# Moving the last chunk of memory-attention query projections into the steps of the memory attention

A Trainium2 kernel in raw Bass, reviewed for correctness before it was run.

## The reference

~~~python
import jax, jax.numpy as jnp
from jax import lax
import numpy as np
import math
D_MODEL = 1024
BATCH = 1
SEQ = 512
DEPTH = 1
HEAD_DIM = 64
N_FOX_HEADS = 8
N_SB_HEADS = 8
FOX_WIDTH = N_FOX_HEADS * HEAD_DIM
SB_WIDTH = N_SB_HEADS * HEAD_DIM
MIX_WIDTH = FOX_WIDTH + SB_WIDTH
IN_COLS = 3 * FOX_WIDTH + 3 * SB_WIDTH + N_FOX_HEADS
Q_BLOCK = 128
N_MEM = 256
N_MEM_HEADS = 4
MEM_HEAD_DIM = D_MODEL // N_MEM_HEADS
D_FF = ((8 * D_MODEL // 3 + 255) // 256) * 256
CONV_WIDTH = 3
EPS = 1e-6
def _rmsnorm(x, g):
    xf = x.astype(jnp.float32)
    y = xf * lax.rsqrt(jnp.mean(xf * xf, axis=-1, keepdims=True) + EPS)
    return (y * g.astype(jnp.float32)).astype(x.dtype)
def _heads(t, n):
    b, s, w = t.shape
    return t.reshape(b, s, n, w // n).transpose(0, 2, 1, 3)
def _merge(t):
    b, n, s, d = t.shape
    return t.transpose(0, 2, 1, 3).reshape(b, s, n * d)
def _sweep(fn, q, *per_query):
    b, h, s, d = q.shape
    n = s // Q_BLOCK
    qb = q.reshape(b, h, n, Q_BLOCK, d).transpose(2, 0, 1, 3, 4)
    extras = [e.reshape(b, h, n, Q_BLOCK).transpose(2, 0, 1, 3) for e in per_query]
    out = lax.map(lambda a: fn(*a), (jnp.arange(n), qb, *extras))
    return out.transpose(1, 2, 0, 3, 4).reshape(b, h, s, d)
def _fox_attention(q, k, v, log_f):
    s_len = q.shape[2]
    scale = HEAD_DIM ** -0.5
    c = jnp.cumsum(log_f.astype(jnp.float32), axis=-1)
    kpos = jnp.arange(s_len)
    def block(i, qi, ci):
        qpos = i * Q_BLOCK + jnp.arange(Q_BLOCK)
        logits = jnp.einsum('bhqd,bhkd->bhqk', qi, k, preferred_element_type=jnp.float32) * scale
        logits = logits + ci[..., None] - c[:, :, None, :]
        logits = jnp.where(kpos[None, :] <= qpos[:, None], logits, -jnp.inf)
        p = jax.nn.softmax(logits, axis=-1)
        return jnp.einsum('bhqk,bhkd->bhqd', p.astype(v.dtype), v)
    return _sweep(block, q, c)
def _stick_breaking_attention(q, k, v):
    s_len = q.shape[2]
    scale = HEAD_DIM ** -0.5
    kpos = jnp.arange(s_len)
    def block(i, qi):
        qpos = i * Q_BLOCK + jnp.arange(Q_BLOCK)
        z = jnp.einsum('bhqd,bhkd->bhqk', qi, k, preferred_element_type=jnp.float32) * scale
        strict = kpos[None, :] < qpos[:, None]
        log_keep = jnp.where(strict, jax.nn.log_sigmoid(-z), 0.0)
        after = lax.cumsum(log_keep, axis=3, reverse=True) - log_keep
        a = jnp.where(strict, jnp.exp(jax.nn.log_sigmoid(z) + after), 0.0)
        return jnp.einsum('bhqk,bhkd->bhqd', a.astype(v.dtype), v)
    return _sweep(block, q)
def _memory_cross_attention(h, m, w_q, w_kv, w_o):
    q = _heads(jnp.einsum('bsd,dc->bsc', h, w_q), N_MEM_HEADS)
    kv = jnp.einsum('bmd,dc->bmc', m, w_kv)
    k, v = jnp.split(kv, 2, axis=-1)
    k, v = _heads(k, N_MEM_HEADS), _heads(v, N_MEM_HEADS)
    logits = jnp.einsum('bhqd,bhkd->bhqk', q, k, preferred_element_type=jnp.float32) * (MEM_HEAD_DIM ** -0.5)
    p = jax.nn.softmax(logits, axis=-1)
    o = jnp.einsum('bhqk,bhkd->bhqd', p.astype(v.dtype), v)
    return jnp.einsum('bsc,cd->bsd', _merge(o), w_o)
def _causal_dwconv(u, w, b):
    s_len = u.shape[1]
    up = jnp.pad(u, ((0, 0), (CONV_WIDTH - 1, 0), (0, 0)))
    y = b
    for i in range(CONV_WIDTH):
        y = y + up[:, i:i + s_len] * w[i]
    return y
def first_inputs(seed: int = 0) -> dict:
    key = jax.random.key(seed)
    ks = jax.random.split(key, 24)
    f32 = jnp.float32
    def nrm(k, shape, fan_in):
        return jax.random.normal(k, shape, f32) * (fan_in ** -0.5)
    def gain(k, shape):
        return 1.0 + 0.02 * jax.random.normal(k, shape, f32)
    return {
        "x": jax.random.normal(ks[0], (BATCH, SEQ, D_MODEL), f32),
        "mem": jax.random.normal(ks[1], (BATCH, N_MEM, D_MODEL), f32),
        "attn_norm_g": gain(ks[2], (DEPTH, D_MODEL)),
        "w_in": nrm(ks[3], (DEPTH, D_MODEL, IN_COLS), D_MODEL),
        "b_forget": jnp.linspace(1.0, 6.0, N_FOX_HEADS, dtype=f32)[None, :]
                    + 0.1 * jax.random.normal(ks[4], (DEPTH, N_FOX_HEADS), f32),
        "fox_out_g": gain(ks[5], (DEPTH, FOX_WIDTH)),
        "sb_out_g": gain(ks[6], (DEPTH, SB_WIDTH)),
        "w_out": nrm(ks[7], (DEPTH, MIX_WIDTH, D_MODEL), MIX_WIDTH),
        "xattn_norm_g": gain(ks[8], (DEPTH, D_MODEL)),
        "mem_norm_g": gain(ks[9], (DEPTH, D_MODEL)),
        "w_mq": nrm(ks[10], (DEPTH, D_MODEL, D_MODEL), D_MODEL),
        "w_mkv": nrm(ks[11], (DEPTH, D_MODEL, 2 * D_MODEL), D_MODEL),
        "w_mo": nrm(ks[12], (DEPTH, D_MODEL, D_MODEL), D_MODEL),
        "ffn_norm_g": gain(ks[13], (DEPTH, D_MODEL)),
        "w_up": nrm(ks[14], (DEPTH, D_MODEL, 2 * D_FF), D_MODEL),
        "conv_w": nrm(ks[15], (DEPTH, CONV_WIDTH, 2 * D_FF), CONV_WIDTH),
        "conv_b": 0.02 * jax.random.normal(ks[16], (DEPTH, 2 * D_FF), f32),
        "w_down": nrm(ks[17], (DEPTH, D_FF, D_MODEL), D_FF),
        "final_norm_g": gain(ks[18], (D_MODEL,)),
    }
def first_block(x, mem, attn_norm_g, w_in, b_forget, fox_out_g, sb_out_g, w_out,
              xattn_norm_g, mem_norm_g, w_mq, w_mkv, w_mo,
              ffn_norm_g, w_up, conv_w, conv_b, w_down, final_norm_g):
    split_at = np.cumsum([FOX_WIDTH, FOX_WIDTH, FOX_WIDTH, SB_WIDTH, SB_WIDTH, SB_WIDTH]).tolist()
    for l in range(DEPTH):
        h = _rmsnorm(x, attn_norm_g[l])
        proj = jnp.einsum('bsd,dc->bsc', h, w_in[l])
        fq, fk, fv, sq, sk, sv, f_logit = jnp.split(proj, split_at, axis=-1)
        log_f = jax.nn.log_sigmoid(f_logit.astype(jnp.float32) + b_forget[l].astype(jnp.float32))
        log_f = log_f.transpose(0, 2, 1)
        fox_o = _merge(_fox_attention(_heads(fq, N_FOX_HEADS), _heads(fk, N_FOX_HEADS),
                                      _heads(fv, N_FOX_HEADS), log_f))
        sb_o = _merge(_stick_breaking_attention(_heads(sq, N_SB_HEADS), _heads(sk, N_SB_HEADS),
                                                _heads(sv, N_SB_HEADS)))
        mixed = jnp.concatenate([_rmsnorm(fox_o, fox_out_g[l]), _rmsnorm(sb_o, sb_out_g[l])], axis=-1)
        x = x + jnp.einsum('bsc,cd->bsd', mixed, w_out[l])
        h = _rmsnorm(x, xattn_norm_g[l])
        m = _rmsnorm(mem, mem_norm_g[l])
        x = x + _memory_cross_attention(h, m, w_mq[l], w_mkv[l], w_mo[l])
        h = _rmsnorm(x, ffn_norm_g[l])
        u = jnp.einsum('bsd,df->bsf', h, w_up[l])
        u = _causal_dwconv(u, conv_w[l], conv_b[l])
        gate, val = jnp.split(u, 2, axis=-1)
        x = x + jnp.einsum('bsf,fd->bsd', jax.nn.silu(gate) * val, w_down[l])
    return _rmsnorm(x, final_norm_g)
DEPTH_2 = 2
CHUNK = 64
N_A = DEPTH_2 // 2
N_B = DEPTH_2 - N_A
GMLP_BLOCK = 128
GATE_DIM = 2 * D_MODEL
A_GROUPS = 8
A_GROUP_DIM = GATE_DIM // A_GROUPS
B_HEADS = 8
QK_NOPE = 128
QK_ROPE = 64
V_HEAD = 128
Q_LORA = 384
KV_LORA = 256
ROPE_THETA = 10000.0
D_FF_2 = 4 * D_MODEL
def rmsnorm(x, g):
    xf = x.astype(jnp.float32)
    y = xf * lax.rsqrt(jnp.mean(xf * xf, axis=-1, keepdims=True) + EPS)
    return (y * g.astype(jnp.float32)).astype(x.dtype)
def layernorm(x, g, b):
    xf = x.astype(jnp.float32)
    mu = jnp.mean(xf, axis=-1, keepdims=True)
    var = jnp.mean(jnp.square(xf - mu), axis=-1, keepdims=True)
    y = (xf - mu) * lax.rsqrt(var + EPS)
    return (y * g.astype(jnp.float32) + b.astype(jnp.float32)).astype(x.dtype)
def rope_angles(positions):
    inv_freq = ROPE_THETA ** (-jnp.arange(0, QK_ROPE, 2, dtype=jnp.float32) / QK_ROPE)
    return positions.astype(jnp.float32)[..., None] * inv_freq
def apply_rope(x, ang):
    xf = x.astype(jnp.float32)
    x1, x2 = jnp.split(xf, 2, axis=-1)
    c, s = jnp.cos(ang), jnp.sin(ang)
    return jnp.concatenate([x1 * c - x2 * s, x2 * c + x1 * s], axis=-1).astype(x.dtype)
def chunk_mask(q_idx, k_idx):
    return (k_idx[None, :] // CHUNK) <= (q_idx[:, None] // CHUNK)
def gmlp_mixer(hn, w_in, ln_g, ln_b, w_s, b_s, w_out):
    B, S, _ = hn.shape
    z = jax.nn.gelu(hn @ w_in, approximate=False)
    u, v = jnp.split(z, 2, axis=-1)
    v = layernorm(v, ln_g, ln_b)
    nb = S // GMLP_BLOCK
    vb = v.reshape(B, nb, GMLP_BLOCK, A_GROUPS, A_GROUP_DIM)
    idx = jnp.arange(GMLP_BLOCK)
    ws = jnp.where(chunk_mask(idx, idx)[None], w_s, jnp.zeros_like(w_s))
    sv = jnp.einsum('gij,bnjgc->bnigc', ws, vb) + b_s.T[None, None, :, :, None]
    return (u * sv.reshape(B, S, GATE_DIM)) @ w_out
def shared_latent_kv(h, positions, src_g, w_kv_a, kv_a_g, w_kv_b):
    B, S, _ = h.shape
    hn = rmsnorm(h, src_g)
    ckv = hn @ w_kv_a
    c_kv, k_pe = ckv[..., :KV_LORA], ckv[..., KV_LORA:]
    c_kv = rmsnorm(c_kv, kv_a_g)
    kv = (c_kv @ w_kv_b).reshape(B, S, B_HEADS, QK_NOPE + V_HEAD)
    k_nope, v = kv[..., :QK_NOPE], kv[..., QK_NOPE:]
    k_pe = apply_rope(k_pe, rope_angles(positions))
    return k_nope, k_pe, v
def chunk_causal_mla_attention(q_nope, q_pe, k_nope, k_pe, v):
    B, S, H, _ = q_nope.shape
    nb = S // Q_BLOCK
    qn = q_nope.reshape(B, nb, Q_BLOCK, H, QK_NOPE).transpose(1, 0, 2, 3, 4)
    qp = q_pe.reshape(B, nb, Q_BLOCK, H, QK_ROPE).transpose(1, 0, 2, 3, 4)
    k_idx = jnp.arange(S)
    scale = (QK_NOPE + QK_ROPE) ** -0.5
    def one_block(args):
        qn_b, qp_b, i = args
        s = (jnp.einsum('bqhd,bkhd->bhqk', qn_b, k_nope).astype(jnp.float32)
             + jnp.einsum('bqhd,bkd->bhqk', qp_b, k_pe).astype(jnp.float32)) * scale
        q_idx = i * Q_BLOCK + jnp.arange(Q_BLOCK)
        s = jnp.where(chunk_mask(q_idx, k_idx)[None, None], s, jnp.finfo(jnp.float32).min)
        p = jax.nn.softmax(s, axis=-1).astype(v.dtype)
        return jnp.einsum('bhqk,bkhd->bqhd', p, v)
    out = lax.map(one_block, (qn, qp, jnp.arange(nb)))
    return out.transpose(1, 0, 2, 3, 4).reshape(B, S, H, V_HEAD)
def mla_mixer(hn, kv, positions, w_q_a, q_g, w_q_b, w_o):
    B, S, _ = hn.shape
    k_nope, k_pe, v = kv
    cq = rmsnorm(hn @ w_q_a, q_g)
    q = (cq @ w_q_b).reshape(B, S, B_HEADS, QK_NOPE + QK_ROPE)
    q_nope = q[..., :QK_NOPE]
    q_pe = apply_rope(q[..., QK_NOPE:], rope_angles(positions)[:, :, None, :])
    o = chunk_causal_mla_attention(q_nope, q_pe, k_nope, k_pe, v)
    return o.reshape(B, S, B_HEADS * V_HEAD) @ w_o
def sq_relu_mlp(hn, w1, w2):
    return jnp.square(jax.nn.relu(hn @ w1)) @ w2
def second_inputs(seed: int = 0) -> dict:
    key = jax.random.key(seed)
    ks = jax.random.split(key, 24)
    def nrm(k, shape, fan_in, mult=1.0):
        return jax.random.normal(k, shape, jnp.float32) * (mult * fan_in ** -0.5)
    def gain(k, shape):
        return 1.0 + 0.05 * jax.random.normal(k, shape, jnp.float32)
    x = jax.random.normal(ks[0], (BATCH, SEQ, D_MODEL), jnp.float32)
    offset = jax.random.randint(ks[1], (BATCH, 1), 0, 4096, dtype=jnp.int32)
    positions = offset + jnp.arange(SEQ, dtype=jnp.int32)[None, :]
    return {
        "x": x,
        "positions": positions,
        "norm_mix_g": gain(ks[2], (DEPTH_2, D_MODEL)),
        "norm_mlp_g": gain(ks[3], (DEPTH_2, D_MODEL)),
        "a_w_in": nrm(ks[4], (N_A, D_MODEL, 2 * GATE_DIM), D_MODEL),
        "a_ln_v_g": gain(ks[5], (N_A, GATE_DIM)),
        "a_ln_v_b": 0.02 * jax.random.normal(ks[6], (N_A, GATE_DIM), jnp.float32),
        "a_w_s": nrm(ks[7], (N_A, A_GROUPS, GMLP_BLOCK, GMLP_BLOCK), GMLP_BLOCK, 0.5),
        "a_b_s": 1.0 + 0.1 * jax.random.normal(ks[8], (N_A, A_GROUPS, GMLP_BLOCK), jnp.float32),
        "a_w_out": nrm(ks[9], (N_A, GATE_DIM, D_MODEL), GATE_DIM),
        "b_w_q_a": nrm(ks[10], (N_B, D_MODEL, Q_LORA), D_MODEL),
        "b_q_norm_g": gain(ks[11], (N_B, Q_LORA)),
        "b_w_q_b": nrm(ks[12], (N_B, Q_LORA, B_HEADS * (QK_NOPE + QK_ROPE)), Q_LORA),
        "b_w_o": nrm(ks[13], (N_B, B_HEADS * V_HEAD, D_MODEL), B_HEADS * V_HEAD),
        "kv_src_norm_g": gain(ks[14], (D_MODEL,)),
        "kv_w_a": nrm(ks[15], (D_MODEL, KV_LORA + QK_ROPE), D_MODEL),
        "kv_a_norm_g": gain(ks[16], (KV_LORA,)),
        "kv_w_b": nrm(ks[17], (KV_LORA, B_HEADS * (QK_NOPE + V_HEAD)), KV_LORA),
        "mlp_w1": nrm(ks[18], (DEPTH_2, D_MODEL, D_FF_2), D_MODEL),
        "mlp_w2": nrm(ks[19], (DEPTH_2, D_FF_2, D_MODEL), D_FF_2, 0.5),
        "final_norm_g": gain(ks[20], (D_MODEL,)),
    }
def second_block(x, positions, norm_mix_g, norm_mlp_g, a_w_in, a_ln_v_g, a_ln_v_b, a_w_s,
              a_b_s, a_w_out, b_w_q_a, b_q_norm_g, b_w_q_b, b_w_o, kv_src_norm_g, kv_w_a,
              kv_a_norm_g, kv_w_b, mlp_w1, mlp_w2, final_norm_g):
    h = x
    kv = None
    for l in range(DEPTH_2):
        hn = rmsnorm(h, norm_mix_g[l])
        if l < N_A:
            h = h + gmlp_mixer(hn, a_w_in[l], a_ln_v_g[l], a_ln_v_b[l], a_w_s[l],
                               a_b_s[l], a_w_out[l])
        else:
            j = l - N_A
            h = h + mla_mixer(hn, kv, positions, b_w_q_a[j], b_q_norm_g[j], b_w_q_b[j], b_w_o[j])
        h = h + sq_relu_mlp(rmsnorm(h, norm_mlp_g[l]), mlp_w1[l], mlp_w2[l])
        if l == N_A - 1:
            kv = shared_latent_kv(h, positions, kv_src_norm_g, kv_w_a, kv_a_norm_g, kv_w_b)
    return rmsnorm(h, final_norm_g)
def setup_inputs(seed=0):
    out = dict(first_inputs(seed))
    for name, value in second_inputs(seed + 1).items():
        if name != "x":
            out[name + "_2"] = value
    return out
def reference(
    x, mem, attn_norm_g, w_in, b_forget, fox_out_g, sb_out_g, w_out, xattn_norm_g, mem_norm_g,
    w_mq, w_mkv, w_mo, ffn_norm_g, w_up, conv_w, conv_b, w_down, final_norm_g, positions_2,
    norm_mix_g_2, norm_mlp_g_2, a_w_in_2, a_ln_v_g_2, a_ln_v_b_2, a_w_s_2, a_b_s_2, a_w_out_2,
    b_w_q_a_2, b_q_norm_g_2, b_w_q_b_2, b_w_o_2, kv_src_norm_g_2, kv_w_a_2, kv_a_norm_g_2,
    kv_w_b_2, mlp_w1_2, mlp_w2_2, final_norm_g_2,
):
    x = first_block(
        x, mem, attn_norm_g, w_in, b_forget, fox_out_g, sb_out_g, w_out, xattn_norm_g,
        mem_norm_g, w_mq, w_mkv, w_mo, ffn_norm_g, w_up, conv_w, conv_b, w_down, final_norm_g,
    )
    return second_block(
        x, positions_2, norm_mix_g_2, norm_mlp_g_2, a_w_in_2, a_ln_v_g_2, a_ln_v_b_2, a_w_s_2,
        a_b_s_2, a_w_out_2, b_w_q_a_2, b_q_norm_g_2, b_w_q_b_2, b_w_o_2, kv_src_norm_g_2,
        kv_w_a_2, kv_a_norm_g_2, kv_w_b_2, mlp_w1_2, mlp_w2_2, final_norm_g_2,
    )
_drawn_inputs = setup_inputs
def setup_inputs(seed=0):
    import zlib
    import numpy as np
    out = dict(_drawn_inputs(seed))
    spreads = {}
    factors = {'fox_out_g': 4.748,
     'sb_out_g': 4.637,
     'xattn_norm_g': 8.0,
     'mem_norm_g': 8.0,
     'ffn_norm_g': 4.35,
     'conv_b': 4.477,
     'a_ln_v_g_2': 4.817,
     'a_ln_v_b_2': 8.0,
     'b_q_norm_g_2': 8.0,
     'kv_src_norm_g_2': 4.44,
     'kv_a_norm_g_2': 3.653}
    for name, (base, spread) in spreads.items():
        noise = np.random.default_rng([zlib.crc32(name.encode()), seed]).standard_normal(out[name].shape)
        drawn = base * np.exp(spread * noise) if base else spread * noise
        out[name] = __import__('jax').numpy.asarray(drawn.astype(out[name].dtype))
    for name, factor in factors.items():
        out[name] = (out[name] * factor).astype(out[name].dtype)
    return out
~~~

## The kernel before

This version passed the check below.

Parts that the change does not touch are left out, as marked.

~~~python
from contextlib import ExitStack
import numpy as np
import concourse.bass as bass
from concourse import mybir
F32 = mybir.dt.float32
F32R = mybir.dt.float32r
I32 = mybir.dt.int32
ALU = mybir.AluOpType
ACT = mybir.ActivationFunctionType
AX = mybir.AxisListType
P = 128
S = 512
D = 1024
KT = D // P
TT = S // P
NMEM = 256
MT = NMEM // P
HEADS = 8
HD = 64
MEM_HEADS = 4
D_FF = 2816
GATE = 2048
D_FF_2 = 4096
Q_LORA, KV_LORA = 384, 256
NOPE, ROPE, VH = 128, 64, 128
MLA_HEADS = 8
EPS = 1e-6
MASKED = -1.5 * 2.0 ** 127
LARGEST = float(np.finfo(np.float32).max)
CONSTANTS = 10
SLOT = 2048
COLS = 256
PIECES = 2
GATE_CHUNK = 2
MLP_TILES, MLP_PIECES = 110, 85
GATE_PAIRS = 8
GATE_TILES, GATE_PIECES = 8 * GATE_PAIRS // 2, 7 * GATE_PAIRS + 4 * GATE_PAIRS // 2
VECTORS = [
# ... lines 39 to 44 left out
COLUMN = {}
# ... lines 46 to 50 left out
NVEC = _at
# ... lines 52 to 54 left out
def weight_stream(w):
# ... lines 56 to 60 left out
    def rows(name, granule):
# ... lines 62 to 64 left out
        return SLOT, KT, parts, 0
    def quarter(name, granule, half, tiles=4):
        v = w[name].rearrange("(k p) n -> p k n", p=P)
        def parts(raw):
# ... lines 69 to 118 left out
def build(nc, w, out):
    x_in, mem_in = w["x"], w["mem"]
    freq = nc.inline_tensor(np.tile((np.float32(10000.0) ** (-np.arange(0, ROPE, 2, dtype=np.float32)
                                    / np.float32(ROPE))).astype(np.float32), 4).reshape(P, 1), name="inv_freq")
    with ExitStack() as ctx:
        def sb(name, shape, dt=F32):
            return ctx.enter_context(nc.sbuf_tensor(name, shape, dt))
        def sem(name):
            return ctx.enter_context(nc.semaphore(name))
# ... lines 128 to 213 left out
        bank = [ctx.enter_context(nc.psum_tensor(f"bank{i}", [P, S], F32)) for i in range(8)]
        tile_bank, s_bank, pt_bank, o_bank = bank[0:4], bank[4:6], bank[6], bank[7]
        col_bank, stat_bank, f_bank = pt_bank, o_bank, s_bank[1]
        x_bank = [s_bank[1], pt_bank, o_bank, s_bank[0]]
# ... lines 218 to 284 left out
        left_ready = sem("left_ready")
        left_made = sem("left_made")
        kept_full = sem("kept_full")
        kept_taken = sem("kept_taken")
        y_squared = sem("y_squared")
        y_std = sem("y_std")
        y_inv = sem("y_inv")
        y_gained = sem("y_gained")
        h_passed = sem("h_passed")
        gate_loaded = {name: sem(f"gate_loaded_{name}") for name in ("B11", "B21", "B22", "T1", "T2", "T3", "T4")}
        gate_summed = {name: sem(f"gate_summed_{name}") for name in ("T1", "T2", "T3", "T4")}
        gate_left_made = sem("gate_left_made")
        gate_left_hi = sem("gate_left_hi")
        gate_left_ready = sem("gate_left_ready")
        gate_full = sem("gate_full")
        gate_copied = sem("gate_copied")
        gate_read = sem("gate_read")
        tap_made = sem("tap_made")
        rope_copied = sem("rope_copied")
        rope_used = sem("rope_used")
        out_vector = sem("out_vector")
        out_scalar = sem("out_scalar")
        stored = sem("stored")
        def cols_view(t, slot):
            return t[:, slot, :].rearrange("p (k n) -> p k n", n=COLS)
        def rows_view(t, slot):
            return t[:, slot, :].rearrange("p (k n) -> p k n", k=2)
        def quarter_view(t, slot):
            return t[:, slot, :].rearrange("p (k n) -> p k n", k=4)
        def gain(name, i=0):
            c = COLUMN[name] + i
            return vec[:, c:c + 1]
        UNITS = [(h, i) for h in range(8) for i in range(TT)]
        BLOCKS = [(h, i) for i in range(TT) for h in range(HEADS)]
        KEYS_AT = [s for s in range(16) for _ in range(2)]
        SB_VALUES_AT = range(16, 32)
        MEM_VALUES_AT = [s for s in range(10) for _ in range(2)] + list(range(14, 26))
        TURN_AT = (4, 8)
        MIX_AT = range(26, 34)
        MEM_UNITS = [(h, i) for h in range(MEM_HEADS) for i in range(TT)]
        FOX_PIECES, SB_PIECES = (5, 6, 9, 10, 13, 14, 18, 20, 27, 28, 33, 34), (1, 2, 5, 6, 10, 12, 22, 23, 27, 29)
        MEM_PIECES, MLA_PIECES = (2, 3, 14, 15, 18, 19), (4, 8, 14, 15, 22, 23, 30, 31)
        MEM_LOWS = (3, 4, 15, 16, 18, 19)
        GATED_HI = [g_hi[:, 0:4, :], h_hi[:, 0:4, :], h_hi[:, 4:8, :], g_hi[:, 0:4, :]]
        GATED_LO = [g_lo[:, 0:4, :], h_lo[:, 0:4, :], h_lo[:, 4:8, :], g_lo[:, 0:4, :]]
        GROUP = {"fox": HEADS, "sb": HEADS, "mem": 2, "mla": TT}
        KV_AT = (1, 2, 4, 5, 7, 8, 10, 11)
        COMMON_HIGHS = 5
        def head_halves(h):
            if h == 0:
                return (g_hi[:, 0, :], g_lo[:, 0, :]), (g_hi[:, 1, :], g_lo[:, 1, :])
            if h % 2 == 0:
                return (h_hi[:, 0, :], h_lo[:, 0, :]), (h_hi[:, 1, :], h_lo[:, 1, :])
            if h < 4:
                return (g_hi[:, 2, :], g_lo[:, 2, :]), (g_hi[:, 3, :], g_lo[:, 3, :])
            return (h_hi[:, 3, :], h_lo[:, 3, :]), (h_hi[:, 4, :], h_lo[:, 4, :])
        def own_rows(h):
            return slice(ROPE * (h % 2), ROPE * (h % 2) + ROPE)
        def other_rows(h):
            return own_rows(h + 1)
        LAG = 3
        fox_prob = [at(16384, S), at(16896, S), at(18432, S)]
        late_prob = [at(16384, S), at(16896, S), at(18944, S)]
        four_prob_t = {"fox": [at(17408, S), at(17920, S), at(18944, S), at(20992, S)],
                       "sb": [at(17408, S), at(17920, S), at(18944, S), rstd[:, 1, :]]}
        mem_value_halves = [t.rearrange("p (k n) -> p k n", n=D) for t in (mem_value_hi, mem_value_lo)]
        mem_prob_halves = [t.rearrange("p (b k n) -> p b k n", b=2, n=256) for t in (mem_prob_hi, mem_prob_lo)]
        def mem_prob_of(t, u):
            return t[:, u // 2 % 2, :, P * (u % 2):P * (u % 2) + P]
        def prob_t_of(kind, u):
            return four_prob_t[kind][u % 4] if kind in four_prob_t else prob_t[:, u % 2, :]
        def prob_of(kind, u):
            return {"fox": fox_prob, "sb": sb_prob}.get(kind, late_prob)[u % 3]
        def keys(kind, i):
            return NMEM if kind == "mem" else P * (i + 1)
        CHUNKS, ENDS, LOADS, START = [], [], [], []
        passed, loads = 0, [0, 0]
        stream, NOT_SHARED, GATE_AT = weight_stream(w)
        def slot_of(c):
# ... lines 364 to 380 left out
        MLP_AT = (NOT_SHARED, len(CHUNKS))
        MLA_OUT = range(NOT_SHARED + 10, NOT_SHARED + 14)
        SHARED = [c >= NOT_SHARED and c not in MLA_OUT for c in range(len(CHUNKS))]
# ... lines 384 to 402 left out
        GRANULES = D_FF_2 // 512
        LAST = GRANULES - 1
        PRODUCTS = ("P1", "P2", "P6", "P4", "P7", "P5", "P3")
        FORM_OF = {"P1": "B11", "P2": "B21", "P6": "T2", "P4": "T4", "P7": "T3", "P5": "T1", "P3": "B22"}
        LEFT_OF = {"P1": (slice(0, 2), 0), "P2": (slice(2, 4), 0), "P6": (slice(0, 2), 0), "P4": (slice(2, 4), 256),
                   "P7": (slice(0, 2), 256), "P5": (slice(2, 4), 0), "P3": (slice(0, 2), 0)}
        LEFTS_BEFORE = {"P1": 1, "P2": 3, "P6": 5, "P4": 5, "P7": 5, "P5": 6, "P3": 7}
        TURN_JOBS = [(0, 0), (0, 1), (1, 0), (1, 1), (0, 2), (0, 3), (1, 2), (1, 3)]
        KEPT = {"P1": (s_bank[0], s_bank[1]), "P2": (pt_bank, o_bank)}
# ... lines 412 to 464 left out
        GATE_PRODUCTS = ("P5", "P1", "P6", "P7", "P2", "P4", "P3")
        GATE_LEFT = {"P5": "s1", "P1": "a11", "P6": "s2", "P7": "s3", "P2": "a12", "P4": "a22", "P3": "s4"}
# ... lines 467 to 507 left out
        GATE_W = GateBlocks()
        assert GATE_W.tiles == GATE_TILES and len(GATE_W.used_by) == GATE_PIECES and GATE_PIECES % 4 == 0
        READ = {"u2": 1, "u3": 2, "c22": 3, "c21": 4, "c12": 5}
# ... lines 511 to 513 left out
        MLP = [Blocks(m) for m in range(2)]
# ... lines 515 to 631 left out
        def _(pool):
# ... lines 633 to 635 left out
            G = nc.gpsimd
# ... lines 637 to 751 left out
        def _(pe):
            chunk, tile, h_n, g_n, stats = Count(), Count(), Count(), Count(), Count()
            unit, group = Count(), Count()
            def wait_chunk():
                pe.wait_ge(w_split, by_vector(chunk.n + 1))
                if SHARED[chunk.n]:
                    pe.wait_ge(w_split_pool, by_pool(chunk.n + 1))
            def next_bank():
                if tile.n >= 4:
                    pe.wait_ge(tile_taken, tile.n - 3)
                return tile_bank[tile.n % 4]
            def full(last):
                last.then_inc(tile_full, 1)
                tile.n += 1
            def split_sum(dst, stationary, moving, arrive=None, part=None):
                n = len(stationary)
                for k in part or range(n):
# ... lines 769 to 774 left out
                return last
            def h_tiles(n=KT, first=0, cut=slice(0, S)):
                return [(h_hi[:, first + k, cut], h_lo[:, first + k, cut]) for k in range(n)]
            def mem_tiles(cut=slice(0, NMEM)):
                views = [t[:].rearrange("p a b -> p (a b)").rearrange("p (k n) -> p k n", n=NMEM) for t in (g_hi, g_lo)]
                return [(views[0][:, k, cut], views[1][:, k, cut]) for k in range(KT)]
            def w_tiles(n, cut, view=cols_view):
                slot = slot_of(chunk.n)
                return [(view(w_hi, slot)[:, k, cut], view(w_lo, slot)[:, k, cut]) for k in range(n)]
# ... lines 784 to 823 left out
            def by_token(arrive=None, between=lambda: None, at_part=(0, TT - 1)):
                first = tile.n
                for half in range(2):
                    for t in range(TT):
                        token_part(first, half, t, range(4), arrive)
                        if (half, t) == at_part:
                            between()
            def back(granule, tiles=range(KT), in_h=False):
                p = granule % 2
                if tiles[0] == 0:
# ... lines 834 to 867 left out
            def stat(acc, tokens=S, by_col=False, bank=stat_bank):
# ... lines 869 to 879 left out
                stats.n += 1
            def attention(kind, units, scores, values, n_after=lambda s: None, v_tiles=0, late=lambda s: 0):
                n = len(units)
                per = GROUP[kind]
# ... lines 884 to 886 left out
                for s in range(n + lag + 1):
                    if s < n:
                        u = first + s
                        if s == 0 or late(s - 1) != late(s):
                            pe.wait_ge(tile_taken, v_end - v_tiles - late(s))
                        if u >= 2:
                            pe.wait_ge(s_taken, u - 1)
# ... lines 894 to 958 left out
            def turn_mem(n):
                if n == 0:
                    pe.wait_ge(mem_loaded, 16)
                b = next_bank()
                for t in range(MT):
                    last = nc.tensor.transpose(b[:, P * t:P * t + P], mem_stage[:, t, P * n:P * n + P], ident[:])
                full(last)
            def mem_keys(piece):
                j, quarter = piece % 8 // 4, piece % 4
                if piece % 8 == 0:
                    wait_chunk()
                dst = next_bank()[:, 0:NMEM] if quarter == 0 else tile_bank[tile.n % 4][:, 0:NMEM]
                last = split_sum(dst, w_tiles(KT, slice(P * j, P * j + P)), mem_tiles(),
                                 part=range(2 * quarter, 2 * quarter + 2))
                if quarter == 3:
                    full(last)
                if piece % 8 == 7:
                    chunk.n += 1
            def mem_values_of(piece):
                half, granule, tok, k = piece // 16, piece % 16 // 8, piece % 8 // 4, piece % 4
                if piece % 8 == 0:
                    wait_chunk()
                if granule == 0 and k == 0:
                    pe.wait_ge(tile_taken, mem_values_first + 2 * half + tok - 3)
                dst = tile_bank[(mem_values_first + 2 * half + tok) % 4][:]
                a_hi, a_lo = mem_tiles(slice(P * tok, P * tok + P))[4 * granule + k]
                b_hi, b_lo = w_tiles(4, slice(0, 512), quarter_view)[k]
                ends = granule == 1 and k == 3
                nc.tensor.matmul(dst, a_hi, b_hi, start=(granule == 0 and k == 0), stop=False)
                nc.tensor.matmul(dst, a_hi, b_lo, start=False, stop=False)
                last = nc.tensor.matmul(dst, a_lo, b_hi, start=False, stop=ends)
                if ends:
                    full(last)
                if piece % 8 == 7:
                    chunk.n += 1
            def fox_scores(h, i, dst):
                return nc.tensor.matmul(dst, fox_q[0:HD + 1, h, P * i:P * i + P], fox_k[0:HD + 1, h, 0:P * (i + 1)],
# ... lines 996 to 1015 left out
            def first_part(n, k):
# ... lines 1017 to 1023 left out
                stationary = [tuple(quarter_view(v, q // 4)[:, q % 4, cut] for v in (w_hi, w_lo)) for q in range(KT)]
                return split_sum(tile_bank[n][:], stationary, h_tiles(), part=range(k, k + 1))
            turn_x(0)
            turn_x(1)
# ... lines 1028 to 1037 left out
            for pair in ((0, 1), (2, 3)):
                for k in range(4, KT):
                    for n in pair:
                        last = first_part(n, k)
                        if k == KT - 1:
                            full(last)
                    if pair[0] == 2 and k == 5:
                        pe.wait_ge(x_copied, KT)
                        spread(1, stat_bank[:], diag_x)
                        spread(2, col_bank[:, 0:NMEM], diag_mem)
            chunk.n += 2
            h_n.n += KT
            wait_chunk()
            gate = cols_view(w_hi, slot_of(chunk.n))
            for k in range(KT):
                nc.tensor.matmul(f_bank[:], gate[:, k, 0:P], h_hi[:, k, :], start=(k == 0), stop=False)
                last = nc.tensor.matmul(f_bank[:], gate[:, k, 0:P], h_lo[:, k, :], start=False, stop=(k == KT - 1))
            last.then_inc(f_full, 1)
            chunk.n += 1
            for n in range(4):
                by_feature(first=n % 2, tiles=n % 2 + 1, pair=True)
# ... lines 1059 to 1066 left out
            def first_queries(ks):
                if ks[0] == 0:
                    wait_chunk()
                dst = next_bank() if ks[0] == 0 else tile_bank[tile.n % 4]
                last = split_sum(dst[:], w_tiles(KT, slice(0, P)), h_tiles(), part=ks)
                if ks[-1] == KT - 1:
                    full(last)
            def beside_fox(s):
                if s >= len(BLOCKS):
                    n = 2 * (s - len(BLOCKS))
                    first_queries(range(n, n + 2))
                for piece, at_step in enumerate(KEYS_AT):
                    if s == at_step:
                        mem_keys(piece)
                if s in SB_VALUES_AT:
                    piece = s - SB_VALUES_AT[0]
                    ks = range(2 * (piece % 2), 2 * (piece % 2) + 2)
                    token_part(values_first, piece // 8, piece % 8 // 2, ks)
            attention("fox", BLOCKS, fox_scores, features_of(fox_v), beside_fox, v_tiles=4)
            by_feature(first=1)
            mix_sums(squares_fox, 0, 8)
# ... lines 1088 to 1092 left out
            def beside_sb(s):
                for piece, at_step in enumerate(MEM_VALUES_AT):
                    if s == at_step:
                        mem_values_of(piece)
                if s in MIX_AT:
                    of_fox(0, s - MIX_AT[0])
            def of_fox(half, piece):
                n, ks = piece // 2, range(2 * (piece % 2), 2 * (piece % 2) + 2)
                if piece == 0:
                    wait_chunk()
                    pe.wait_ge(mixed_ready, 4)
                dst = next_bank() if piece % 2 == 0 else tile_bank[tile.n % 4]
                last = split_sum(dst[:], w_tiles(4, slice(P * n, P * n + P), quarter_view), h_tiles(4), part=ks)
                if piece % 2:
                    full(last)
                if piece == 7:
                    chunk.n += 1
            mem_values_first = tile.n
            attention("sb", BLOCKS, sb_scores, features_of(sb_v), beside_sb, late=lambda s: max(0, 3 - s // 2))
            for piece in range(8):
                of_fox(1, piece)
                if piece == 2:
                    mix_sums(squares_sb, 0, 16)
                elif piece == 5:
                    spread(4, stat_bank[:], diag_sb)
            moving = [(g_hi[:, k, :], g_lo[:, k, :]) for k in range(4)]
            wait_chunk()
            first = tile.n
            for k in range(4):
                pe.wait_ge(g_ready, g_n.n + k + 1)
                for n in range(4):
                    if k == 0:
                        pe.wait_ge(tile_taken, first + n - 3)
                    last = split_sum(tile_bank[(first + n) % 4][:], w_tiles(4, slice(P * n, P * n + P), quarter_view),
                                     moving, part=range(k, k + 1))
                    if k == 3:
                        full(last)
            g_n.n += 4
            chunk.n += 1
            wait_chunk()
            for n in range(4):
                dst = next_bank()
                full(split_sum(dst[:], w_tiles(4, slice(P * n, P * n + P), quarter_view), moving))
            chunk.n += 1
            by_feature(arrive=h_n.n, between=lambda: stat(sq[:, 0, :]))
            h_n.n += KT
            for c in range(3):
                by_feature()
            def mem_scores(h, i, dst):
                return several([(dst, mem_q[:, 2 * h + k, P * i:P * i + P], mem_k[:, 2 * h + k, :], k == 0, k == 1)
                                for k in range(2)])
            def mem_values(h, i, prob_halves):
                (v_hi, v_lo), (p_hi, p_lo) = mem_value_halves, prob_halves
                ops = []
                for j in range(2):
                    dst, cut = o_bank[:, 256 * j:256 * j + 256], slice(256 * h + P * j, 256 * h + P * j + P)
                    for k in range(MT):
                        ops += [(dst, v_hi[:, k, cut], p_hi[:, k, :], k == 0, False),
                                (dst, v_hi[:, k, cut], p_lo[:, k, :], False, False),
                                (dst, v_lo[:, k, cut], p_hi[:, k, :], False, k == MT - 1)]
                return several(ops)
            attention("mem", MEM_UNITS, mem_scores, mem_values,
                      lambda s: back((s - 9) // 4, [(s - 9) % 4 * 2, (s - 9) % 4 * 2 + 1]) if s >= 9 else None,
                      late=lambda s: max(0, 6 - 2 * (s // TT)))
            back(2, [6, 7])
            back(3)
            by_feature(arrive=h_n.n, between=lambda: stat(sq[:, 0, :]))
            h_n.n += KT
            by_feature(passing=True)
            by_feature(arrive=h_n.n)
            h_n.n += KT
            for c in range(3):
                by_feature()
            down()
            def gate_product(name, u):
                pe.wait_ge(w_split, GATE_W.lows(name, u))
                if u == 0 and name == "P3":
                    pe.wait_ge(gate_left_ready, 4)
                if name == "P2":
                    pe.wait_ge(gate_copied, 2 * u + 1)
                elif name in ("P4", "P3"):
                    pe.wait_ge(gate_read, 5 * u + READ["u2" if name == "P4" else "c22"])
                elif u and name == "P1":
                    pe.wait_ge(gate_copied, 2 * u)
                elif u:
                    pe.wait_ge(gate_read, 5 * (u - 1) + READ[{"P5": "u3", "P6": "c21", "P7": "c12"}[name]])
                form_hi, form_lo = [of_k(GATE_W.ring(t, name, u)) for t in (w_hi, w_lo)]
                left_hi, left_lo = gate_left_of[GATE_LEFT[name]]
                dst = GATE_W.bank(name, u)
                fresh = name not in ("P2", "P3")
                for f in range(2):
                    region, cut = dst[:, 256 * f:256 * f + 256], slice(P * f, P * f + P)
                    for k in range(4):
                        nc.tensor.matmul(region, form_hi[:, k, cut], left_hi[:, k, :], start=(fresh and f == 0 and k == 0),
                                         stop=False, skip_group_check=True)
                        nc.tensor.matmul(region, form_hi[:, k, cut], left_lo[:, k, :], start=False, stop=False,
                                         skip_group_check=True)
                        last = nc.tensor.matmul(region, form_lo[:, k, cut], left_hi[:, k, :], start=False, stop=(k == 3),
                                                skip_group_check=True)
                last.then_inc(gate_full, 1)
            def gate_down(n):
                moving = [(g_hi[:, k, :], g_lo[:, k, :]) for k in range(4)]
                first = tile.n
                for half in range(2):
                    pieces = [[GATE_W.ring(t, "down", (n, half), j).rearrange("p (k n) -> p k n", k=2) for j in range(2)] for t in (w_hi, w_lo)]
                    cuts = [[tuple(of[k // 2][:, k % 2, P * c:P * c + P] for of in pieces) for k in range(4)] for c in range(4)]
                    if half == 0:
                        for k in range(4):
                            pe.wait_ge(w_split, GATE_W.lows("down", (n, 0), k // 2))
                            pe.wait_ge(g_ready, g_n.n + k + 1)
                            for c in range(4):
                                if k == 0:
                                    pe.wait_ge(tile_taken, first + c - 3)
                                last = split_sum(tile_bank[(first + c) % 4][:], cuts[c], moving, part=range(k, k + 1))
                                if k == 3:
                                    full(last)
                        g_n.n += 4
                    else:
                        pe.wait_ge(w_split, GATE_W.lows("down", (n, 1), 1))
                        for c in range(4):
                            full(split_sum(next_bank()[:], cuts[c], moving))
            pe.wait_ge(gate_left_ready, 3)
            pe.wait_ge(std_done, stats.n)
            for n in range(1, GATE_PAIRS // 2 + 1):
# ... lines 1217 to 1219 left out
                gate_down(n)
            back(3, in_h=True)
            def two_stats():
                pe.wait_ge(acc_ready, stats.n + 2)
# ... lines 1224 to 1238 left out
            for half in range(2):
                b = next_bank()
                for g in range(4):
                    last = nc.tensor.transpose(b[:, P * g:P * g + P], ws_stage[:, 4 * half + g, :], ident[:])
                full(last)
            by_token()
            for half in range(2):
                b = next_bank()
                if half == 0:
                    pe.wait_ge(gm_ready, 1)
                full(nc.tensor.matmul(b[:], ones[:], ws_t[:, 4 * half:4 * half + 4, :], start=True, stop=True))
            for i in range(3):
                by_feature()
                by_feature()
            by_feature()
            def spatial(n):
                for c in range(4):
                    b = next_bank()
                    for t in range(TT):
                        last = nc.tensor.matmul(b[:, P * t:P * t + P], gm_v[:, t, 512 * n + P * c:512 * n + P * c + P],
                                                ws_t[:, 2 * n + c // 2, :], start=True, stop=True)
                    full(last)
            def out_half(n, half):
                wait_chunk()
                for c in range(4):
                    dst = next_bank()
                    for k in range(4):
                        if half == 0 and c == 0:
                            pe.wait_ge(g_ready, g_n.n + k + 1)
                        last = split_sum(dst[:], w_tiles(4, slice(P * c, P * c + P), quarter_view),
                                         [(GATED_HI[n][:, q, :], GATED_LO[n][:, q, :]) for q in range(4)],
                                         part=range(k, k + 1))
                    full(last)
                if half == 0:
                    g_n.n += 4
                chunk.n += 1
            pe.wait_ge(gm_ready, 2)
            spatial(0)
# ... lines 1277 to 1282 left out
            def up_chunk(b, c):
                pe.wait_ge(w_split, b.lows("up", c, 1))
                halves = [[b.ring(t, "up", c, j).rearrange("p (k n) -> p k n", n=COLS) for j in range(2)] for t in (w_hi, w_lo)]
                for j in range(2):
                    cut = slice(P * j, P * j + P)
                    weights = [tuple(of[k // 4][:, k % 4, cut] for of in halves) for k in range(KT)]
                    dst = next_bank()[:]
                    for part in (range(0, 5), range(5, KT)):
                        last = split_sum(dst, weights, h_tiles(), h_n.n if c == 0 and j == 0 else None, part)
                        if c == 0 and j == 1 and part[0] == 0:
                            stat(sq[:, 0, :])
                    full(last)
                if c == 0:
                    h_n.n += KT
            def turn_tokens(half, t):
                b = next_bank()
                for q in range(4):
                    last = nc.tensor.transpose(b[:, P * q:P * q + P], x[:, 4 * half + q, P * t:P * t + P], ident[:])
                full(last)
            def product(b, n, name):
                pe.wait_ge(w_split, b.lows(name, n))
# ... lines 1304 to 1309 left out
                for t in range(2):
                    dst = (KEPT[name][t] if kept else next_bank())[:]
                    for f in range(1 if b.m else 2):
                        region = dst if b.m else dst[:, 256 * f:256 * f + 256]
# ... lines 1314 to 1322 left out
                    if not kept:
                        full(last)
                if kept:
                    last.then_inc(kept_full, 1)
# ... lines 1327 to 1430 left out
        def _(dve):
            V = nc.vector
# ... lines 1433 to 1495 left out
            def back_tile(n):
                take(lambda b: V.tensor_tensor(x[:, n, :], b[:], x[:, n, :], ALU.add))
            def back(last=None):
                for n in range(KT):
                    back_tile(n)
# ... lines 1501 to 1518 left out
            def scaled(dst, by, factor=None):
# ... lines 1520 to 1523 left out
                return fn
            def attention(kind, units, out_group, between):
                n, per, lag = len(units), GROUP[kind], LAG
                first = unit.n
                for s in range(n + lag + 2):
# ... lines 1529 to 1547 left out
                    if s < n and kind != "sb":
# ... lines 1549 to 1556 left out
                        else:
                            V.tensor_reduce(neg_max[:, u % 2:u % 2 + 1], s_tile, AX.X, ALU.max,
                                            negate=True).then_inc(s_max, 1)
                    if kind == "mem" and 0 <= s - lag < n:
                        u = first + s - lag
                        dve.wait_ge(mem_prob_high, s - lag + 1)
# ... lines 1563 to 1698 left out
            dve.wait_ge(masks_ready, 1)
            attention("fox", BLOCKS, mixed_group, beside_fox)
            def beside_queries(n):
                if n % 2:
                    split_low()
                if n == 1:
                    row_of_mixed(diag_fox)
            head_queries(lambda r: r, beside_queries)
            scale_mixed(3, "fox_out_g")
            sb_keys(lambda c: split_low() if c == 0 else None)
            keep_order(V.memset(stick[:, S:S + 1], 1.0))
            settle()
            def beside_sb(s):
                if s - 1 in TURN_AT:
                    for j in range(2):
                        low_of_mixed(h_lo, h_hi, 2 * TURN_AT.index(s - 1) + j, mixed_ready)
                for c in range(4):
                    if s == MEM_VALUES_AT[16 * (c // 2) + 11 + 4 * (c % 2)] + 1:
                        mem_values_of(c // 2, c % 2)
                    if s == MIX_AT[2 * c + 1] + 1:
                        back_tile(c)
                if s - 1 in SB_PIECES:
                    split_low(1)
            attention("sb", BLOCKS, mixed_group, beside_sb)
            split_low()
            back_tile(4)
            row_of_mixed(diag_sb)
            back_tile(5)
            back_tile(6)
            scale_mixed(4, "sb_out_g")
            for n in range(4):
                low_of_mixed(g_lo, g_hi, n, g_ready)
                g_n.n += 1
            back_tile(7)
            split_low()
            down("xattn_norm_g")
            sum_squares(sq, KT)
            split_low()
            finish_rstd(rstd[:, 0, :])
            for n in range(KT):
                take(scaled(mem_q[:, n, :], rstd[:, 0, :], 256 ** -0.5))
                if n in (1, 3, 5):
                    split_low()
                if n in (2, 4):
                    k = n // 2 - 1
                    dve.wait_ge(mem_value_high, k + 1)
                    V.tensor_tensor(mem_value_halves[1][:, k, :], mem_v[:, k, :], mem_value_halves[0][:, k, :].bitcast(F32),
                                    ALU.subtract).then_inc(mem_value_ready, 1)
            def lows_of_group(granule):
                for j in range(2):
                    lo_g(granule, j, t_buf[:, j, :])
            def mem_group(g, b):
                lows_done()
                V.tensor_copy(t_buf[:, :, 256 * (g % 2):256 * (g % 2) + 256],
                              b[:].rearrange("p (j n) -> p j n", j=2)).then_inc(o_taken, 1)
            def beside_mem(s):
                if s >= 8 and s % 4 == 0:
                    lows_of_group(s // 4 - 2)
                if s >= 10:
                    for j in range(2):
                        back_tile(2 * (s - 10) % 8 + j)
                if s in MEM_LOWS:
                    split_low(1)
            attention("mem", MEM_UNITS, mem_group, beside_mem)
            for n in (6, 7):
                back_tile(n)
            split_low()
            back("ffn_norm_g")
            V.memset(conv_u[:, :, 0:2], 0.0)
            V.tensor_tensor(mix0_gain, vec[:, COLUMN["final_norm_g"]:COLUMN["final_norm_g"] + KT],
                            vec[:, COLUMN["mix0"]:COLUMN["mix0"] + KT], ALU.mult)
            sum_squares(sq, KT)
            split_low()
            finish_rstd(rstd[:, 0, :])
            taps = Count()
            def w_col(name, pair, j):
                return gain(name, 2 * pair + (j % 2) + 22 * (j // 2))
            def take_first_up():
                def first_up(j):
                    take(lambda b: V.tensor_tensor(conv_u[:, j, 2:], b[:], rstd[:, 0, :], ALU.mult))
                first_up(0)
                scale_normed(range(KT))
                split_low()
                for n in range(KT):
                    low_half(h_lo[:, n, :], h_hi[:, n, :], h_scaled[:, n, :], None, h_ready)
                for j in range(1, 4):
                    first_up(j)
                split_low()
            def scale_normed(tiles):
                for n in tiles:
                    V.scalar_tensor_tensor(h_scaled[:, n, :], x[:, n, :], gain("ffn_norm_g", n), rstd[:, 0, :],
                                           ALU.mult, ALU.mult).then_inc(tap_made, 1)
                    taps.n += 1
            def pair_taps(pair, tiles):
                for j in tiles:
                    acts.n += 1
# ... lines 1795 to 1802 left out
            def up_taps(pair, after):
                for j in range(4):
                    acts.n += 1
                    dve.wait_ge(act_out, acts.n)
                    bank_of_up = tile_bank[tile.n % 4]
                    V.scalar_tensor_tensor(conv_y[:, j, 1:S], bank_of_up[:, 0:S - 1], w_col("conv_w1", pair, j),
                                           conv_y[:, j, 1:S], ALU.mult, ALU.add).then_inc(tap_made, 1)
# ... lines 1810 to 2077 left out
            def rope_angles(step):
# ... lines 2079 to 2101 left out
                else:
# ... lines 2103 to 2108 left out
                    settle()
                    V.tensor_scalar(y, y, 3.1415925, -3.1415925, ALU.min, ALU.max).then_inc(t_made, 1)
                    made.n += 1
            def low_piece(b, kind, n, j=0):
# ... lines 2113 to 2154 left out
            def squared_mlp(m):
# ... lines 2156 to 2236 left out
                for t in range(2):
                    fold_bank(c11[:, part[t], :], "P2", t).then_inc(kept_taken, 1)
                rectified(2)
                together(p7, p7, p6, ALU.add)
# ... lines 2241 to 2373 left out
        def _(act):
            A = nc.scalar.activation
# ... lines 2376 to 2415 left out
            def root(row, col, row_src, col_src, width):
# ... lines 2417 to 2422 left out
                ins.then_inc(std_done, 1)
            def back(last=False, name=None):
                if not last:
                    tile.n += KT
# ... lines 2427 to 2446 left out
            def hi_g(granule, from_t=True):
                for j in range(2):
# ... lines 2449 to 2451 left out
                    high_half(g_hi[:, 2 * (granule % 2) + j, :], t_buf[:, j, :])
            def attention(kind, units, n_after=lambda s: None, n_group=lambda g: None):
                n, per, lag = len(units), GROUP[kind], LAG
                first = unit.n
                for s in range(n + lag + 2):
                    if 0 <= s - lag < n:
# ... lines 2458 to 2462 left out
                        if kind == "mem":
                            act.wait_ge(pv_done, max(first, u - u % 2 - 2))
                            A(mem_prob_of(mem_prob_halves[0], u), pt_bank[:, 0:nk].rearrange("p (k n) -> p k n", n=P),
                              ACT.Copy).then_inc(mem_prob_high, 1)
# ... lines 2467 to 2987 left out
def kernel(**inputs):
# ... lines 2989 to 3015 left out
    w = {n: nc.dram_tensor(n, v.shape, mybir.dt.from_np(v.dtype), kind="ExternalInput").ap()
         for n, v in arrays.items()}
    out = nc.dram_tensor("out", (1, S, D), F32, kind="ExternalOutput").ap()
# ... lines 3019 to 3022 left out
~~~

## The change

The memory attention needs query tiles 6 and 7 only for its last head, so their projection need not finish before the attention begins. The change projects six query tiles up front and spreads the remaining weight chunk over attention steps 1 to 8, as eight pieces of two contraction tiles each. The TensorEngine then has matmul work while the softmax engines process the first heads. VectorE scales the two late tiles at its steps 5 and 9, and the staged `tile_taken` waits are shifted to match.

~~~diff
--- before.py
+++ after.py
@@ -320,8 +320,9 @@
         SB_VALUES_AT = range(16, 32)
         MEM_VALUES_AT = [s for s in range(10) for _ in range(2)] + list(range(14, 26))
         TURN_AT = (4, 8)
         MIX_AT = range(26, 34)
+        LAST_QUERIES_AT = range(1, 9)
         MEM_UNITS = [(h, i) for h in range(MEM_HEADS) for i in range(TT)]
         FOX_PIECES, SB_PIECES = (5, 6, 9, 10, 13, 14, 18, 20, 27, 28, 33, 34), (1, 2, 5, 6, 10, 12, 22, 23, 27, 29)
         MEM_PIECES, MLA_PIECES = (2, 3, 14, 15, 18, 19), (4, 8, 14, 15, 22, 23, 30, 31)
         MEM_LOWS = (3, 4, 15, 16, 18, 19)
@@ -1135,10 +1136,26 @@
                 full(split_sum(dst[:], w_tiles(4, slice(P * n, P * n + P), quarter_view), moving))
             chunk.n += 1
             by_feature(arrive=h_n.n, between=lambda: stat(sq[:, 0, :]))
             h_n.n += KT
-            for c in range(3):
+            for c in range(2):
                 by_feature()
+            def last_queries(piece):
+                j, quarter = piece // 4, piece % 4
+                if piece == 0:
+                    wait_chunk()
+                dst = next_bank() if quarter == 0 else tile_bank[tile.n % 4]
+                last = split_sum(dst[:], w_tiles(KT, slice(P * j, P * j + P)), h_tiles(),
+                                 part=range(2 * quarter, 2 * quarter + 2))
+                if quarter == 3:
+                    full(last)
+                if piece == 7:
+                    chunk.n += 1
+            def beside_mem(s):
+                if s in LAST_QUERIES_AT:
+                    last_queries(s - LAST_QUERIES_AT[0])
+                if s >= 9:
+                    back((s - 9) // 4, [(s - 9) % 4 * 2, (s - 9) % 4 * 2 + 1])
             def mem_scores(h, i, dst):
                 return several([(dst, mem_q[:, 2 * h + k, P * i:P * i + P], mem_k[:, 2 * h + k, :], k == 0, k == 1)
                                 for k in range(2)])
             def mem_values(h, i, prob_halves):
@@ -1150,11 +1167,9 @@
                         ops += [(dst, v_hi[:, k, cut], p_hi[:, k, :], k == 0, False),
                                 (dst, v_hi[:, k, cut], p_lo[:, k, :], False, False),
                                 (dst, v_lo[:, k, cut], p_hi[:, k, :], False, k == MT - 1)]
                 return several(ops)
-            attention("mem", MEM_UNITS, mem_scores, mem_values,
-                      lambda s: back((s - 9) // 4, [(s - 9) % 4 * 2, (s - 9) % 4 * 2 + 1]) if s >= 9 else None,
-                      late=lambda s: max(0, 6 - 2 * (s // TT)))
+            attention("mem", MEM_UNITS, mem_scores, mem_values, beside_mem, late=lambda s: 4 - 2 * (s // TT))
             back(2, [6, 7])
             back(3)
             by_feature(arrive=h_n.n, between=lambda: stat(sq[:, 0, :]))
             h_n.n += KT
@@ -1734,10 +1749,12 @@
             down("xattn_norm_g")
             sum_squares(sq, KT)
             split_low()
             finish_rstd(rstd[:, 0, :])
-            for n in range(KT):
+            def take_query(n):
                 take(scaled(mem_q[:, n, :], rstd[:, 0, :], 256 ** -0.5))
+            for n in range(6):
+                take_query(n)
                 if n in (1, 3, 5):
                     split_low()
                 if n in (2, 4):
                     k = n // 2 - 1
@@ -1751,8 +1768,10 @@
                 lows_done()
                 V.tensor_copy(t_buf[:, :, 256 * (g % 2):256 * (g % 2) + 256],
                               b[:].rearrange("p (j n) -> p j n", j=2)).then_inc(o_taken, 1)
             def beside_mem(s):
+                if s in (LAST_QUERIES_AT[3] + 1, LAST_QUERIES_AT[7] + 1):
+                    take_query(6 + (s > LAST_QUERIES_AT[7]))
                 if s >= 8 and s % 4 == 0:
                     lows_of_group(s // 4 - 2)
                 if s >= 10:
                     for j in range(2):
~~~

## The check

The check is the build for the chip, then a run in the instruction-level simulator with its race detector on. The run must end, and the outputs must be finite and agree with the reference within bounds. The ways it can end:

A. it passes
B. a data race: two accesses to the same memory (SBUF, PSUM or DRAM) that nothing orders, a PSUM bank conflict among them
C. a semaphore race: a wait that different increments can meet, or an increment or clear that is not ordered with a wait and can change what the wait sees
D. deadlock or hang: instructions wait on each other for ever, whether the build finds the cycle, the simulator stops, or the run times out
E. NaN or inf turns up in an output or on the way
F. wrong values: finite, but they differ from the reference by more than the check allows
G. a read of memory that was never written or still holds another tile's data, or an access out of bounds
H. the build refuses the kernel: no space, an operand or instruction that the hardware rules do not allow, or a check of the builder such as low-precision accumulation
I. the chip stops the program with an error

## The review, before the run

Names: Q0..Q3 are the four query weight chunks and O0..O3 the four output-projection chunks that `back` consumes. Tiles 6 and 7 come from Q3.

**Tile counts: safe.** Assuming `v_end` is `tile.n` on entry, it now stands after six query tiles. `late=lambda s: 4 - 2 * (s // TT)` gives waits at v_end-4, v_end-2, v_end and v_end+2 at s = 0, 4, 8 and 12. These are query tiles 0-1, 2-3, 4-5 and 6-7, which heads 0 to 3 read. PE fills both late tiles by s=8 and `back` begins at s=9. VectorE takes them at 5 and 9 and starts `back_tile` at 10, so the orders agree.

**PSUM: safe.** Each late tile stays in `tile_bank[tile.n % 4]` from quarter 0 to `full(last)`, and `next_bank` waits for the earlier user. Interleaved score and value matmuls use other banks.

**Indices: safe.** Four quarters of `range(2 * quarter, 2 * quarter + 2)` cover KT=8 for each of j=0,1. `chunk.n` advances once, at piece 7.

**Operands that live longer.** `h_hi`/`h_lo` are now read until s=8, and `rstd[:, 0, :]` until VectorE step 9. Any probability scratch aliasing them would race. Those allocations are not shown, so a small risk remains.

**Weight slots: the doubtful place.** The visible code points to two slots in `w_hi`/`w_lo`. `first_part` reads slots 0 and 1 for the first two chunks. The gate ring works in half-slot pieces and asserts `GATE_PIECES % 4 == 0`. The older schedules fit as well: in fox, mem-key chunks occupy steps 0-3, 4-7, 8-11 and 12-15, and `FOX_PIECES` (5,6), (9,10), (13,14) each fall just after the chunk two earlier has ended. So chunk c reuses the slot of c-2 and must wait for PE to finish c-2.

Which chunk is split at `MEM_LOWS = (3, 4, 15, 16, 18, 19)`? `back` consumes O0 at s=9-12, O1 at 13-16 and O2 from 17.
- The pair (15,16) cannot be O1, since PE needs O1 at 13, before VectorE can reach 15.
- The pair (3,4) cannot be O2, since O0 is still unconsumed then.
- So (3,4) is O1, (15,16) is O2 and (18,19) is O3. O0 is the `split_low()` after n=5 in the query loop.

O1 is two chunks after Q3, so it takes Q3's slot. Before the change, Q3 was finished before step 0. Now PE finishes it at piece 7, at s=8, while `MEM_PIECES` (2,3,...) and `MEM_LOWS` (3,4,...) are unchanged.

Following the engines:
- The high half of O1, listed at 2 in `MEM_PIECES`, must wait for Q3's last tile.
- VectorE at step 3 calls `split_low(1)` and waits for that high half. It has issued `s_max` for units 0 to 3 at most.
- Without further maxima no further scores can be taken, so `s_taken` reaches at most 4. If ScalarE itself blocks at step 2, it reaches at most 3.
- PE runs `pe.wait_ge(s_taken, u - 1)`. Relative to the first unit, u=5 needs 4 and u=6 needs 5. PE stops at step 5 or 6, with at most pieces 0 to 4 done.
- Pieces 5 to 7 never run, Q3 never ends and O1's slot is never released.

The cycle is PE → softmax → O1 split → Q3's end → PE. It is the unsatisfiable set of semaphore waits that the Trainium skill's page "Debugging Trainium Hangs" lists as a cause of kernel-level hangs. It does not depend on timing.

**Alternatives.** A third slot would let O1 take Q2's slot, and the change would pass. If the high-half writer relied on program order instead of an explicit wait for Q3, the result would be an overwrite race. The `ENDS` bookkeeping suggests explicit waits.

**Numerics.** Only the schedule changes, and the accumulation order per tile is the same.

The least trust belongs to the unchanged `MEM_PIECES`/`MEM_LOWS` beside `LAST_QUERIES_AT = range(1, 9)`.

A 9%, B 6%, C 1%, D 79%, E 1%, F 2%, G 1%, H 1%, I 0%.

Forecast: D

## The result

The version deadlocked.

~~~text
DeadlockException: Deadlock detected!
simulate(): machine quiescent with 25 timeline(s) still parked — deadlock:
  core 0 I-130: parked on SemWait { wait: SyncWait { sync_type: semaphore, id: 135, ant_name: Some("w_split"), wait_mode: sem_ge_imm, wait_value: Some(62), wait_reg: None }, receive_overhead_ns: 0 }
  core 0 I-13339: parked on SemWait { wait: SyncWait { sync_type: semaphore, id: 160, ant_name: Some("mem_prob_high"), wait_mode: sem_ge_imm, wait_value: Some(1), wait_reg: None }, receive_overhead_ns: 7 }
  core 0 I-13341: parked on DeviceAcquire { device: Engine { engine: DVE, component: WAIT_STAGE }, role: OTHER, parts: DeviceParts { mask: 65535, mode: 0 } }
  core 0 I-13343: parked on DeviceAcquire { device: Engine { engine: DVE, component: WAIT_STAGE }, role: OTHER, parts: DeviceParts { mask: 65535, mode: 0 } }
  core 0 I-13345: parked on DeviceAcquire { device: Engine { engine: DVE, component: WAIT_STAGE }, role: OTHER, parts: DeviceParts { mask: 65535, mode: 0 } }
  core 0 I-13347: parked on DeviceAcquire { device: Engine { engine: DVE, component: WAIT_STAGE }, role: OTHER, parts: DeviceParts { mask: 65535, mode: 0 } }
  core 0 I-13349: parked on DeviceAcquire { device: Engine { engine: DVE, component: WAIT_STAGE }, role: OTHER, parts: DeviceParts { mask: 65535, mode: 0 } }
  core 0 I-13351: parked on DeviceAcquire { device: Engine { engine: DVE, component: WAIT_STAGE }, role: OTHER, parts: DeviceParts { mask: 65535, mode: 0 } }
  core 0 I-13353: parked on DeviceAcquire { device: Engine { engine: DVE, component: WAIT_STAGE }, role: OTHER, parts: DeviceParts { mask: 65535, mode: 0 } }
  core 0 I-13355: parked on DeviceAcquire { device: Engine { engine: DVE, component: WAIT_STAGE }, role: OTHER, parts: DeviceParts { mask: 65535, mode: 0 } }
  core 0 I-17332: parked on SemWait { wait: SyncWait { sync_type: semaphore, id: 137, ant_name: Some("tile_full"), wait_mode: sem_ge_imm, wait_value: Some(68), wait_reg: None }, receive_overhead_ns: 8 }
  core 0 I-17334: parked on DeviceAcquire { device: Engine { engine: Activation, component: WAIT_STAGE }, role: OTHER, parts: DeviceParts { mask: 65535, mode: 0 } }
  core 0 I-3139: parked on DeviceAcquire { device: Engine { engine: PE, component: WAIT_STAGE }, role: OTHER, parts: DeviceParts { mask: 65535, mode: 0 } }
  core 0 I-3139: parked on SemWait { wait: SyncWait { sync_type: semaphore, id: 156, ant_name: Some("s_taken"), wait_mode: sem_ge_imm, wait_value: Some(67), wait_reg: None }, receive_overhead_ns: 29 }
  core 0 I-3140: pa
~~~

## The repair

A later version passed the same check. Against the failing version:

~~~diff
--- before.py
+++ after.py
@@ -318,20 +318,20 @@
         BLOCKS = [(h, i) for i in range(TT) for h in range(HEADS)]
         KEYS_AT = [s for s in range(16) for _ in range(2)]
         SB_VALUES_AT = range(16, 32)
         MEM_VALUES_AT = [s for s in range(10) for _ in range(2)] + list(range(14, 26))
         TURN_AT = (4, 8)
         MIX_AT = range(26, 34)
         LAST_QUERIES_AT = range(1, 9)
         MEM_UNITS = [(h, i) for h in range(MEM_HEADS) for i in range(TT)]
         FOX_PIECES, SB_PIECES = (5, 6, 9, 10, 13, 14, 18, 20, 27, 28, 33, 34), (1, 2, 5, 6, 10, 12, 22, 23, 27, 29)
-        MEM_PIECES, MLA_PIECES = (2, 3, 14, 15, 18, 19), (4, 8, 14, 15, 22, 23, 30, 31)
-        MEM_LOWS = (3, 4, 15, 16, 18, 19)
+        MEM_PIECES, MLA_PIECES = (9, 10, 14, 15, 18, 19), (4, 8, 14, 15, 22, 23, 30, 31)
+        MEM_LOWS = (10, 11, 15, 16, 18, 19)
         GATED_HI = [g_hi[:, 0:4, :], h_hi[:, 0:4, :], h_hi[:, 4:8, :], g_hi[:, 0:4, :]]
         GATED_LO = [g_lo[:, 0:4, :], h_lo[:, 0:4, :], h_lo[:, 4:8, :], g_lo[:, 0:4, :]]
         GROUP = {"fox": HEADS, "sb": HEADS, "mem": 2, "mla": TT}
         KV_AT = (1, 2, 4, 5, 7, 8, 10, 11)
         COMMON_HIGHS = 5
         def head_halves(h):
             if h == 0:
                 return (g_hi[:, 0, :], g_lo[:, 0, :]), (g_hi[:, 1, :], g_lo[:, 1, :])
             if h % 2 == 0:
~~~

## Why

**The fault.** `LAST_QUERIES_AT = range(1, 9)` moves the last query chunk (Q3 in the review) from before the memory attention into its steps 1 to 8. PE finishes Q3's second tile at piece 7, in step 8. The schedule `MEM_PIECES = (2, 3, ...)` and `MEM_LOWS = (3, 4, ...)` was left alone. It still lists the split of an output-projection chunk at 2 to 4, into the weight slot that Q3 occupies.

**What the tool shows.**

- PE is parked on `s_taken` >= 67. The visible wait is `pe.wait_ge(s_taken, u - 1)`, so u = 68. Fox and stick-breaking use 32 units each (`BLOCKS`), so if PE counts `first` as VectorE does (`first = unit.n`), the memory attention starts at 64. PE is then at step 4.
- I-17332 is parked on `tile_full` >= 68, with I-17334 queued behind it at the Activation engine. This is ScalarE's wait.
- I-13339 is parked on `mem_prob_high` >= 1, with VectorE instructions queued behind it. The line `dve.wait_ge(mem_prob_high, s - lag + 1)` gives 1 at s = 3, since `LAG = 3`.

Count 68 fits Q3's last tile. The six projections of the first block give 24 tiles, and the memory transposes 8. Memory keys give 8 and memory values 4. The output projection gives 16, and six queries are done up front. That is 66, so Q3 supplies 67 and 68. The sum relies on some call sites that are left out.

**The cycle in code order.**

1. ScalarE waits for tile 68. By the count above and by the repair, the waiter is the first memory weight piece, listed for step 2; the lines that issue it are left out.
2. PE's holder is `full(last)` of piece 7 in step 8. PE stands earlier, at the head of step 4. It has issued pieces 0 to 2 at most, so `tile_full` is short even of tile 67.
3. PE waits for `s_taken` 67, the third memory unit. The blocked softmax does not supply it.
4. VectorE at step 3 waits for the first probability high half. ScalarE produces it under `if 0 <= s - lag < n:`, at its own step 3, since its `lag` is set from `LAG` too, and never gets there.

So ScalarE waits for PE, and PE waits for a score bank that the softmax does not release. VectorE's wait and the `w_split` >= 62 wait of I-130 look like consequences. Which engine issues I-130 is not shown.

**The repair.** It changes two lines, and both matter. `MEM_PIECES` now lists the first pair at 9 and 10, so the wait for Q3's last tile no longer comes before work that PE's step 8 needs. `MEM_LOWS` moves the matching low halves to 10 and 11, behind the highs. PE first needs that chunk at s = 13, where `(s - 9) // 4` becomes 1, so the split is still in time.

Moving only one line should not work. With the highs left at step 2, ScalarE blocks as before. With the lows left at step 3, VectorE would wait for highs listed at 9. Neither variant was run. The repair is a cure: the guard on the slot stays and can now be met. The tile counts, the `late` formula, `take_query` and the matmul pieces are untouched: Q3 still ends at PE's step 8, and the version that passed needed no change there.

**Not settled.** The slot guard's text and the order inside ScalarE's step are left out. Where in its step ScalarE stopped, and which instruction increments `s_taken`, cannot be read here.

## On a chip

A chip would hang too, because the cycle lies in semaphore values and program order and no timing can break it. This rests on the code and on the Trainium skill's page "Debugging Trainium Hangs", which names an unsatisfiable set of semaphore waits as a cause of kernel hangs that end in an execution timeout. It was not run on a chip.

## The review in hindsight

The forecast and the cause were right. The deciding step was to work out which chunk the early pair splits ("So (3,4) is O1") and then to set its slot against Q3's new end: "Now PE finishes it at piece 7, at s=8, while `MEM_PIECES` (2,3,...) and `MEM_LOWS` (3,4,...) are unchanged." The repair changes exactly those two lines.

Two details were off. The review said "VectorE at step 3 calls `split_low(1)` and waits for that high half." The tool has VectorE at `mem_prob_high` >= 1, the probability wait inside the attention step. The printed line `dve.wait_ge(mem_prob_high, s - lag + 1)` gives value 1 at step 3, so a stalled ScalarE could already be seen to stop VectorE in that step, though the order of the two waits within it is not printed.

The review also concluded "PE stops at step 5 or 6, with at most pieces 0 to 4 done." The unmet value 67 means u = 68, which is step 4. Its bound for a ScalarE block at step 2 ("it reaches at most 3") held, but it took the third unit as already released, while in the run the count stayed below 3. Neither slip touches the cycle.

## What to carry to other kernels

When work moves later so that it runs beside another phase, find everything that reuses what the work releases, and compare the new release step with each reuse step in every engine's schedule. Hand-written step tables are part of the dependency graph: a table left unchanged can place a wait ahead of the step that satisfies it. When the wait sits inside a loop that also feeds the releasing engine, count how far that engine's lookahead lets it run; here two score banks stopped PE at step 4 while the release was at step 8.
